# A change to a kernel

A Trainium2 kernel in raw Bass. Each change is traced through the code before it is run; then its result is given, and at the end why.

## The inputs

From the reference program:

~~~python
D_MODEL = 1024
BATCH = 1
SEQ = 512
DEPTH = 1
HEAD_DIM = 64
RWKV_HEADS = 8
RWKV_WIDTH = RWKV_HEADS * HEAD_DIM
DECAY_LORA = 32
AAA_LORA = 32
ATTN_HEADS = 8
ATTN_WIDTH = ATTN_HEADS * HEAD_DIM
MIX_WIDTH = RWKV_WIDTH + ATTN_WIDTH
Q_RANK = 256
KV_RANK = 128
IDX_HEADS = 4
IDX_DIM = 64
TOPK_MAX = 256
Q_BLOCK = 128
NORM_EPS = 1e-6
LN_EPS = 1e-5
GN_EPS = 64e-5
SHIFT_SIZES = [RWKV_WIDTH, RWKV_WIDTH, RWKV_WIDTH, DECAY_LORA, AAA_LORA]
SHIFT_COLS = sum(SHIFT_SIZES)
IN_SIZES = [SHIFT_COLS, RWKV_WIDTH, Q_RANK, KV_RANK, IDX_DIM, IDX_HEADS, ATTN_WIDTH]
IN_COLS = sum(IN_SIZES)
SHIFT_SPLITS = np.cumsum(SHIFT_SIZES)[:-1].tolist()
IN_SPLITS = np.cumsum(IN_SIZES)[:-1].tolist()
D_A = D_MODEL
K_A = 3
D_B = D_MODEL
K_B = 31
N_MEM = 256
N_HEADS = 4
HEAD_DIM_2 = D_MODEL // N_HEADS
D_ATT = N_HEADS * HEAD_DIM_2
N_BRANCH = 3
D_FF = 2816
K_F = 3
EPS = 1e-6
IN_SPLITS_2 = (3 * D_A, 3 * D_A + 2 * D_B, 3 * D_A + 2 * D_B + D_ATT)
_drawn_inputs = setup_inputs
def setup_inputs(seed=0):
    out = dict(first_inputs(seed))
    for name, value in second_inputs(seed + 1).items():
        if name != "x":
            out[name + "_2"] = value
    return out
def setup_inputs(seed=0):
    import zlib
    import numpy as np
    out = dict(_drawn_inputs(seed))
    spreads = {}
    factors = {'k_k': 200.0,
     'gn_b': 5.464,
     'q_norm_g': 4.515,
     'kv_norm_g': 7.221,
     'kidx_g': 4.918,
     'kidx_b': 8.0,
     'norm_mix_g_2': 2.976,
     'norm_mem_g_2': 25.097,
     'b_gate_2': 8.0,
     'conv_b_bias_2': 18.218,
     'ln_b_g_2': 63.256,
     'ln_b_b_2': 64.0,
     'norm_ffn_g_2': 13.893,
     'norm_final_g_2': 22.62,
     'w_up': 2.744,
     'gn_g': 3.164}
    for name, (base, spread) in spreads.items():
        noise = np.random.default_rng([zlib.crc32(name.encode()), seed]).standard_normal(out[name].shape)
        drawn = base * np.exp(spread * noise) if base else spread * noise
        out[name] = __import__('jax').numpy.asarray(drawn.astype(out[name].dtype))
    for name, factor in factors.items():
        out[name] = (out[name] * factor).astype(out[name].dtype)
    return out
~~~

## The kernel

This version passes the check below. Parts that the changes do not touch are left out, as marked.

~~~python
from contextlib import ExitStack
import numpy as np
import concourse.bass as bass
from concourse import mybir
F32 = mybir.dt.float32
F32R = mybir.dt.float32r
ALU = mybir.AluOpType
ACT = mybir.ActivationFunctionType
X_AXIS = mybir.AxisListType.X
P = 128
D = 1024
T = 512
CH = D // P
NT = T // P
HD = 64
# ... lines 16 to 20 left out
FC = FF // P
TOPK = 128
KAPPA = float(np.exp(-0.5))
NORM_EPS, LN_EPS, GN_EPS, EPS2 = 1e-6, 1e-5, 64e-5, 1e-6
# ... lines 25 to 27 left out
BANKS = 8
NQ = NT * NH
BLK = 32
# ... lines 31 to 33 left out
def weight_units():
    units = []
    def add(what, i, pieces, nk=CH, k0=0):
        units.append((what, i, nk, [(at, w, col, n, k0) for at, w, col, n in pieces]))
# ... lines 38 to 40 left out
    for half in range(2):
        for what, col in (("r", C_R), ("k", C_K), ("v", C_V), ("g", C_G)):
            add(what, half, [(0, "w_in", col + 256 * half, 256)])
    for half in range(2):
# ... lines 45 to 79 left out
        for k0, nk in ((0, 8), (8, 8), (16, 6)):
# ... lines 81 to 96 left out
FIRST_POOL_UNIT = 9
# ... lines 98 to 101 left out
def build(nc, dram, out):
    units = weight_units()
    NU = len(units)
    ctx = ExitStack()
    with ctx:
# ... lines 107 to 110 left out
        def sem(name):
            if name not in sems:
                sems[name] = ctx.enter_context(nc.semaphore(name))
            return sems[name]
        w_raw = [at(f"w_raw{s}", 8192 * s, [CH, 256]) for s in range(2)]
        w_hi = [at(f"w_hi{s}", 16384 + 8192 * s, [CH, 256], F32R) for s in range(2)]
        w_lo = [at(f"w_lo{s}", 32768 + 8192 * s, [CH, 256], F32R) for s in range(2)]
        x_res = at("x_res", 49152, [CH, T])
        op_hi = at("op_hi", 81920, [CH, T], F32R)
        op_lo = at("op_lo", 98304, [CH, T], F32R)
        ident = at("ident", 114688, [P])
        ones = at("ones", 115200, [P])
# ... lines 123 to 126 left out
        rs = at("rs", 131456, [T])
# ... lines 128 to 217 left out
        act_hi = at("act_hi", R0, [FC, T], F32R)
        act_lo = at("act_lo", R0 + 45056, [16, T], F32R)
        act_lo2 = at("act_lo2", 65536, [FC - 16, T], F32R)
        sq3 = at("sq3", 81920, [CH, T])
# ... lines 222 to 233 left out
        tok_rs = misc[:, 99:103]
# ... lines 235 to 241 left out
        ps = [ctx.enter_context(nc.psum_tensor(f"bank{b}", [P, T], F32)) for b in range(BANKS)]
        def decay_home(i, j):
            return prep_odd[j][:, 0:T] if i % 2 else prep[j][:, 0:T]
        def pcol(name, i=0):
            c = PARAM_AT[name] + i
            return par[:, c:c + 1]
        full = [sem(f"bank_full{b}") for b in range(BANKS)]
        free = [sem(f"bank_free{b}") for b in range(BANKS)]
        seq = {}
        used = [0] * BANKS
        CONV_BANK = BANKS - 1
        def take(eng, key):
            b, n = seq[key]
            eng.wait_ge(full[b], n + 1)
            return ps[b]
        def evac(ins, key):
            ins.then_inc(free[seq[key][0]], 1)
        def evacuated(eng, key):
            b, n = seq[key]
            eng.wait_ge(free[b], n + 1)
        def filled(eng, key):
            b, n = seq[key]
            eng.wait_ge(full[b], n + 1)
# ... lines 265 to 271 left out
        hi_ready, lo_ready = sem("w_hi_ready"), sem("w_lo_ready")
        def lo_count(u, halves=2):
            return min(u + 1, FIRST_POOL_UNIT) + max(0, 2 * (u - FIRST_POOL_UNIT) + halves)
        unit_last = {}
# ... lines 276 to 278 left out
        def _(pe):
            turn, ring = [0], list(range(BANKS))
            def bank(key):
                b = ring[turn[0] % len(ring)]
                turn[0] += 1
                assert key not in seq, key
                seq[key] = b, used[b]
                used[b] += 1
                if used[b] > 1:
                    pe.wait_ge(free[b], used[b] - 1)
                return ps[b]
            def done(ins, key):
                ins.then_inc(full[seq[key][0]], 1)
            def transposes(key, blocks, rows=P):
                b = bank(key)
                for j, src in enumerate(blocks):
                    mm = nc.tensor.transpose(b[:, j * P:j * P + rows], src, ident[0:rows, 0:rows])
                done(mm, key)
            def sum_chunks(key, sq, n, width, ready):
                b = bank(key)
                for c in range(n):
                    pe.wait_ge(sem(ready), c + 1)
                    mm = nc.tensor.matmul(b[:, 0:width], ones[:, :], sq[:, c, 0:width], start=c == 0, stop=c == n - 1)
                done(mm, key)
            unit = [0]
            def next_unit(what):
                u = unit[0]
                unit[0] += 1
                assert units[u][0] == what, (units[u], what)
                pe.wait_ge(hi_ready, u + 1)
                pe.wait_ge(lo_ready, lo_count(u, 1))
                return u
            def token_sums(key, sq, b=None):
                if b is None:
                    b = bank(key)
                for n, c in enumerate((0, CH - 2, CH - 1)):
                    if n:
                        pe.wait_ge(sem("sq_" + key), c + 1)
                    else:
                        pe.wait_ge(sem("summed_" + key), 1)
                    for t in range(NT):
                        mm = nc.tensor.matmul(b[:, t:t + 1], sq[:, c, t * P:t * P + P], ones[:, 0:1], start=n == 0 and t == 0,
                                              stop=n == 2, skip_group_check=True)
                done(mm, key)
            def spread(key, col, b=None):
                if b is None:
                    b = bank(key)
# ... lines 326 to 337 stand in the diff
                    mm = nc.tensor.matmul(b[:, 0:width], l, xh[:, x0 + k, 0:width], start=False,
                                          stop=stop and k == ks[-1])
                return mm
            def plain(t):
                return lambda k, width: t[:, k, 0:width]
            def unit_tiles(what, i, xh, xl, width=T, tiles=2, ready=None, branch=None, order=range(CH), between=None):
                u = next_unit(what)
                keys = [(what, i, m) if branch is None else (what, branch, i, m) for m in range(tiles)]
# ... lines 346 to 351 left out
                else:
                    bs = [bank(key) for key in keys]
                    for n, k in enumerate(order):
# ... lines 355 to 358 left out
                        for m in range(tiles):
                            mm = tile(bs[m], u, m * P, width, xh, xl, start=n == 0, stop=n == CH - 1, ks=[k])
                            if n == CH - 1:
                                done(mm, keys[m])
                unit_last[u] = keys[-1]
            oh, ol = op_hi, plain(op_lo)
            xh, xl = raw_hi, plain(raw_lo)
            def column_sums(key, squares, rows=slice(0, P)):
                b = bank(key)
                for n, sq in enumerate(squares):
# ... lines 369 to 372 left out
            def raw_unit(what, tiles, at_step):
# ... lines 374 to 376 left out
                bs = [bank((what, 0, m)) for m in range(tiles)]
# ... lines 378 to 384 left out
            def first_step(u, m, k):
                if m == 0:
# ... lines 387 to 389 left out
                    elif k % 2 == 0:
                        pe.wait_ge(lo_ready, u + 1)
            def second_step(u, m, k):
                if (m, k) == (0, 0):
                    pe.wait_ge(sem("w1_lo"), 1)
                elif (m, k) == (0, CH // 2):
                    pe.wait_ge(lo_ready, u + 1)
# ... lines 397 to 403 left out
            def third_step(u, m, k):
                if k == 0:
                    pe.wait_ge(lo_ready, u + 1)
# ... lines 407 to 506 left out
            def scores(p):
                evacuated(pe, ("q", p))
                evacuated(pe, ("k2", p))
                for j, qs in enumerate(((0, 1), (2,), (3,))):
                    bs = [bank(("s", p, odd, j)) for odd in range(2)]
# ... lines 512 to 543 left out
            def strict_upper(i):
                pe.wait_ge(sem("prep_ready"), i + 1)
                pe.wait_ge(sem("bk_decayed"), 2 * i + 1)
                bs = [bank(("U", i, odd)) for odd in range(2)]
# ... lines 548 to 554 left out
                bs = [bank(("D", i, odd)) for odd in range(2)]
                for c in range(NT):
                    for n in range(4):
                        for odd in range(2):
                            rows, ts = slice(HD * odd, HD * odd + HD), slice(c * P + BLK * n, c * P + BLK * n + BLK)
# ... lines 560 to 567 left out
            def value_grams(c):
                cs = chunk(c)
                for i2 in range(2):
                    bs = [bank(("gk", c, odd, i2)) for odd in range(2)]
# ... lines 572 to 609 left out
            def output_gram(c):
                cs = chunk(c)
                bs = [bank(("rb", c, odd)) for odd in range(2)]
# ... lines 613 to 618 left out
            def side_products(half):
                bs = [bank((name, half)) for name in ("zA", "zB")]
# ... lines 621 to 627 left out
            def side_blocks(half):
                evacuated(pe, ("zA", half))
                evacuated(pe, ("zB", half))
                bs = {name: bank((name, half)) for name in ("mA", "mB", "mT")}
                for j in range(16):
                    q, cols = 16 * half + j, slice(BLK * j, BLK * j + BLK)
# ... lines 634 to 749 left out
            for c in range(NT):
                cs = chunk(c)
                if c:
                    evacuated(pe, ("p", c - 1))
                    bs = [bank(("scan_x", c, odd)) for odd in range(2)]
# ... lines 755 to 792 left out
                if c < NT - 1:
                    for i in range(NI):
                        for odd in range(2):
                            f = P * i + HD * odd
                            mm = nc.tensor.matmul(b[head_rows(odd), i * HD:i * HD + HD], tok_b[:, c, f:f + HD],
                                                  us_t[c % 2][odd][:, i * HD:i * HD + HD], start=False, stop=True,
                                                  skip_group_check=True)
# ... lines 800 to 826 left out
            for i in range(4):
                u = next_unit("vm")
                b = bank(("vm", i))
                for t in range(2):
                    o = b[:, t * 256:t * 256 + 256]
                    for k in range(CH):
                        if k == CH // 2:
                            pe.wait_ge(lo_ready, lo_count(u))
# ... lines 835 to 855 left out
            for i in range(4):
                u = next_unit("wout")
                bs = [bank(("wout", i, m)) for m in range(2)]
# ... lines 859 to 933 left out
            def gated(branch):
                operand = f"op2_ready{branch}" if branch < 2 else lambda k: evacuated(pe, ("oc", k // 2, k % 2))
                for i in range(4):
                    if branch < 2 or i:
                        unit_tiles("pg", i, oh, ol, branch=branch)
                    if branch == 0 and i == 2:
                        b = bank("ln_var")
                        for c in range(0, CH, 2):
                            pe.wait_ge(sem("paired_ln"), c // 2 + 1)
                            mm = nc.tensor.matmul(b[:, :], ones[:, :], sq2[:, c, :], start=c == 0, stop=c == CH - 2)
# ... lines 944 to 960 left out
            def conv_bank(key):
                seq[key] = CONV_BANK, used[CONV_BANK]
                used[CONV_BANK] += 1
                pe.wait_ge(free[CONV_BANK], used[CONV_BANK] - 1)
                return ps[CONV_BANK]
            def statistics(k):
                pe.wait_ge(sem("plain_ready"), k + 1)
                if k == 3:
                    token_sums("f", sq_f, conv_bank("f"))
                elif k == CH - 1:
                    pe.wait_ge(sem("tok_f_ready"), 1)
                    spread("rs_f", tok_rs, conv_bank("rs_f"))
            unit_tiles("up", 0, plain_hi, plain(plain_lo), ready=statistics)
            for i in range(1, PLAIN_UNITS):
# ... lines 975 to 980 stand in the diff
                    u = next_unit("down")
                    if bs is None:
# ... lines 983 to 992 stand in the diff
                        mm.then_inc(sem("down_used"), 1)
# ... lines 994 to 1003 stand in the diff
            if key[0] == "down_used":
                eng.wait_ge(sem("down_used"), key[1])
            else:
                filled(eng, key)
        @block.sync
        def _(sp):
            w_d, x_d = dram["w_units"], dram["x"]
            for c in range(0, CH, 2):
                sp.dma_start(w_raw[0][:, c:c + 2, :], w_d[0, :, c:c + 2, :]).then_inc(sem(f"w0_arrived{c // 2}"), 16)
                for n in (c, c + 1):
                    sp.dma_start(x_res[:, n, :], x_d[:, n, :]).then_inc(sem(f"x_arrived{n}"), 16)
            for half in range(2):
                ks = slice(4 * half, 4 * half + 4)
                sp.dma_start(w_raw[1][:, ks, :], w_d[1, :, ks, :]).then_inc(sem(f"w1_arrived{half}"), 16)
            sp.dma_start(par[:, :], dram["params"]).then_inc(sem("par_loaded"), 16)
            def load(u):
                nk, n = units[u][2], unit_cols(u)
                sp.wait_ge(hi_ready, u - 1)
                sp.wait_ge(lo_ready, lo_count(u - 2))
                sp.dma_start(w_raw[u % 2][:, 0:nk, 0:n], w_d[u, :, 0:nk, 0:n]).then_inc(w_arrived[u % 2], 16)
            for u in range(2, first_phase2_unit):
                load(u)
                if u == 2:
                    sp.dma_start(wqi[:, :, :], dram["w_qidx"]).then_inc(sem("wqi_loaded"), 16)
            sp.wait_ge(hi_ready, first_phase2_unit - 1)
            sp.wait_ge(lo_ready, lo_count(first_phase2_unit - 2))
            filled(sp, ("ga", 0, 1))
            dw = sem("dsa_w")
            sp.dma_start(wuk[:, :], dram["w_uk"]).then_inc(dw, 16)
            sp.dma_start(wuq[:, :, :], dram["w_uq"]).then_inc(dw, 16)
            sp.dma_start(wuv[:, :], dram["w_uv"]).then_inc(dw, 16)
            evacuated(sp, ("o", NI - 1))
            filled(sp, ("mT", 1))
# ... lines 1037 to 1049 stand in the diff
            def step(ins):
                steps[0] += 1
                ins.then_inc(sem("pool_steps"), 1)
                pool.wait_ge(sem("pool_steps"), steps[0])
            nc.gpsimd.memset(ones[:, :], 1.0).then_inc(sem("consts"), 1)
            pool.wait_ge(sem("consts"), 1)
            nc.gpsimd.affine_select(out=ident[:, :], in_=ones[:, :], compare_op=ALU.is_equal, fill=0.0, base=0,
                                    pattern=[[-1, P]], channel_multiplier=1).then_inc(sem("consts"), 1)
# ... lines 1058 to 1062 left out
            nc.gpsimd.affine_select(out=mask_ar[:, 0, :], in_=ones[:, :], compare_op=ALU.is_gt, fill=0.0, base=0,
                                    pattern=[[1, P]], channel_multiplier=-1).then_inc(sem("consts"), 1)
            pool.wait_ge(sem("consts"), 4)
            nc.gpsimd.affine_select(out=mask_ar[:, 1, :], in_=ones[:, :], compare_op=ALU.is_ge, fill=0.0, base=0,
# ... lines 1067 to 1078 left out
            def split_lo(u):
                nk = units[u][2]
                pool.wait_ge(hi_ready, u + 1)
                slot_used(pool, u - 2)
                pool.wait_ge(lo_ready, lo_count(u - 1))
                for ks in (slice(0, CH // 2), slice(CH // 2, nk)):
                    nc.gpsimd.tensor_tensor(w_lo[u % 2][:, ks, :], w_raw[u % 2][:, ks, :],
                                            w_hi[u % 2][:, ks, :].bitcast(F32), ALU.subtract).then_inc(lo_ready, 1)
            for u in range(FIRST_POOL_UNIT, first_phase2_unit):
                split_lo(u)
            for i in range(NI):
# ... lines 1090 to 1096 left out
                filled(pool, ("bonus", i))
# ... lines 1098 to 1113 left out
            grams_masked(1)
            filled(pool, ("o", NI - 1))
            nc.gpsimd.memset(inv[:, :, :], 0.0).then_inc(sem("zeroed"), 1)
            for u in range(first_phase2_unit, NU):
                if u == first_phase2_unit:
                    filled(pool, ("yv", NT - 1, 1))
                elif u == first_phase2_unit + 1:
# ... lines 1121 to 1129 stand in the diff
            split = [0]
            def split_hi(upto):
                while split[0] <= min(upto, NU - 1):
                    u = split[0]
                    split[0] += 1
                    nk = units[u][2]
                    act.wait_ge(w_arrived[u % 2], raw_count[u])
# ... lines 1137 to 1139 left out
                    A(w_hi[u % 2][:, 0:nk, 0:n], w_raw[u % 2][:, 0:nk, 0:n], ACT.Copy).then_inc(hi_ready, 1)
            roots = [0]
            def root(t=rs[:, :], done="rs_ready"):
                if done == "rs_ready":
                    roots[0] += 1
                    act.wait_ge(sem("var_ready"), roots[0])
                else:
                    act.wait_ge(sem(done.replace("ready", "var")), 1)
                A(t, t, ACT.Sqrt).then_inc(sem(done), 1)
# ... lines 1149 to 1151 left out
            A(misc[:, 127:128], ones[:, 0:1], ACT.Sqrt)
            act.wait_ge(sem("gain_loaded"), 16)
            for c in range(CH):
                if c % 2 == 0:
                    act.wait_ge(sem(f"w0_arrived{c // 2}"), 16)
                    ins = A(w_hi[0][:, c:c + 2, :], w_raw[0][:, c:c + 2, :], ACT.Copy)
                    ins.then_inc(sem("w0_hi") if c < CH - 2 else hi_ready, 1)
                act.wait_ge(sem(f"x_arrived{c}"), 16)
                A(raw_hi[:, c, :], x_res[:, c, :], ACT.Copy, scale=gain[:, c:c + 1]).then_inc(sem("x0_hi"), 1)
            def input_squares(first, last):
                for c in range(first, last):
                    A(sq_x[:, c, :], x_res[:, c, :], ACT.Square).then_inc(sem("sq_x"), 1)
            input_squares(0, 3)
            for half in range(2):
                ks = slice(4 * half, 4 * half + 4)
                act.wait_ge(sem(f"w1_arrived{half}"), 16)
                A(w_hi[1][:, ks, :], w_raw[1][:, ks, :], ACT.Copy).then_inc(hi_ready if half else sem("w1_hi"), 1)
# ... lines 1169 to 1178 left out
            for m in range(2):
                evacuated(act, ("qd", 0, m))
                A(prep[m][:, 0:T], qd[:, m, :], ACT.Square).then_inc(sem("sq_q"), 1)
            hi_chunks((2, 3), "xn")
            evacuated(act, ("kvi", 0, 0))
            A(prep[2][:, 0:T], ckv[:, :], ACT.Square).then_inc(sem("sq_kv"), 1)
# ... lines 1185 to 1194 left out
            A(prep[3][:, 0:T], kidx[:, :], ACT.Square).then_inc(sem("ki_sq"), 1)
# ... lines 1196 to 1212 left out
            for half in range(2):
# ... lines 1214 to 1228 left out
                for i in (2 * half, 2 * half + 1):
                    evacuated(act, ("k", half, i - 2 * half))
                    A(kk_sq[:, i, :], kt[:, i, :], ACT.Square, scale=pcol("k_k", i)).then_inc(sem("kk_sq"), 1)
# ... lines 1232 to 1238 left out
            def decay_and_rate(i):
# ... lines 1240 to 1249 left out
                A(rs[:, :], decay_home(i, 1), ACT.Identity, scale=half_ka[:, i:i + 1], bias=omka[:, i:i + 1]).then_inc(sem("rate_ready"), 1)
# ... lines 1251 to 1370 left out
            for t in range(2):
                A(sq_mem[:, :], mem_tok[:, t, :], ACT.Square, accum_out=rs_mem[:, t:t + 1]).then_inc(sem("mem_sq"), 1)
# ... lines 1373 to 1390 left out
            for k in range(CH):
                b = take(act, ("memT", k - k % 2))[:, MEM * (k % 2):MEM * (k % 2) + MEM]
                A(memn_hi[:, k, :], b, ACT.Copy, scale=pcol("norm_mem_g_2", k)).then_inc(sem("memn_hi"), 1)
# ... lines 1394 to 1396 left out
            for n in range(2):
                cs = slice(4 * n, 4 * n + 4)
                act.dma_start(x_res[:, cs, :], dram["x"][:, cs, :]).then_inc(sem("x_res_loaded"), 16)
            for i in range(NI):
                evacuated(act, ("gn_mean", i))
                A(sq_gn[:, i, :], y_scan[:, i, :], ACT.Square).then_inc(sem("gn_sq"), 1)
# ... lines 1403 to 1416 left out
            A(gn_tok[:, :], gn_tok[:, :], ACT.Sqrt).then_inc(sem("gn_tok_ready"), 1)
# ... lines 1418 to 1425 left out
            for i in range(4):
# ... lines 1427 to 1431 left out
                for c in (2 * i, 2 * i + 1):
                    evacuated(act, ("wout", i, c % 2))
                    A(sq2[:, c, :], x_res[:, c, :], ACT.Square).then_inc(sem("sq_y"), 1)
# ... lines 1435 to 1437 left out
            def mixed_hi(c):
                act.wait_ge(sem("mixn_scaled"), c + 1)
                A(op_hi[:, c, :], ps[MIX_BANKS[c % 2]][:, :], ACT.Copy).then_inc(sem("mixn_hi"), 1)
# ... lines 1441 to 1483 left out
            def gate_steps(branch, before):
                for i in range(4):
# ... lines 1486 to 1498 left out
                    if branch == 0 and i == 1:
                        evacuated(act, "ln_mean")
                        for c in range(CH):
                            A(sq2[:, c, :], conv_b[:, c, :], ACT.Square).then_inc(sem("sq_ln"), 1)
            def ln_sigmoids(first, last):
                for c in range(first, last):
                    act.wait_ge(sem("ln_scaled"), c + 1)
                    A(tmp[1][:, 0:T], tmp[0][:, 0:T], ACT.Sigmoid, bias=pcol("ln_b_b_2", c)).then_inc(sem("ln_sig"), 1)
# ... lines 1507 to 1513 left out
            for i in range(8):
# ... lines 1515 to 1517 left out
                filled(act, ("cv", i, 1))
# ... lines 1519 to 1521 left out
            for i in range(4):
                filled(act, ("wo2", i, 1))
                after_unit()
                if i == 2:
                    A(misc[:, 127:128], ones[:, 0:1], ACT.Sqrt)
                for c in (2 * i, 2 * i + 1):
                    evacuated(act, ("wo2", i, c % 2))
                    A(plain_hi[:, c, :], x_res[:, c, :], ACT.Copy, scale=pcol("norm_ffn_g_2", c)).then_inc(sem("plain_hi"), 1)
                    A(sq_f[:, c, :], x_res[:, c, :], ACT.Square).then_inc(sem("sq_f"), 1)
            root(tok_rs, "tok_f_ready")
# ... lines 1532 to 1535 left out
            for i in range(FC):
                for m in range(2):
                    if i >= 2:
                        act.wait_ge(sem("act_ready"), i - 1)
                    if i < PLAIN_UNITS:
                        act.wait_ge(sem("up_scaled"), 2 * i + m + 1)
                    A(conv_f[i % 2][m][:, 0:T], take(act, ("up", i, m))[:, :], ACT.Copy,
                      scale=pcol("conv_ffn_w_2", 4 * FC + FC * m + i)).then_inc(sem("tap_ready"), 1)
                if i == PLAIN_UNITS or i > PLAIN_UNITS + 1:
                    after_unit()
                evacuated(act, ("up", i, 0))
                A(sig_f[i % 2][:, 0:T], conv_f[i % 2][0][:, 0:T], ACT.Sigmoid).then_inc(sem("cg_sig"), 1)
# ... lines 1548 to 1564 stand in the diff
            steps = [0]
            def link(ins):
                steps[0] += 1
                ins.then_inc(sem("dve_steps"), 1)
                dve.wait_ge(sem("dve_steps"), steps[0])
            split = [0]
            def split_lo(upto):
                while split[0] <= min(upto, FIRST_POOL_UNIT - 1):
                    u = split[0]
                    split[0] += 1
                    nk = units[u][2]
# ... lines 1576 to 1579 left out
                    V.tensor_tensor(w_lo[u % 2][:, 0:nk, 0:n], w_raw[u % 2][:, 0:nk, 0:n],
                                    w_hi[u % 2][:, 0:nk, 0:n].bitcast(F32), ALU.subtract).then_inc(lo_ready, 1)
            roots = [0]
            def variance(key, width, scale, eps):
                b = take(dve, key)
                evac(V.tensor_scalar(rs[:, 0:width], b[:, 0:width], scale, eps, ALU.mult, ALU.add), key)
                evacuated(dve, key)
                V.reciprocal(rs[:, 0:width], rs[:, 0:width]).then_inc(sem("var_ready"), 1)
                roots[0] += 1
                dve.wait_ge(sem("rs_ready"), roots[0])
            def parts(src, hi, lo, name):
                link(V.tensor_copy(hi, src))
                V.tensor_tensor(lo, src, hi.bitcast(F32), ALU.subtract).then_inc(sem(name), 1)
            def normed_chunk(src, gain, c, width, r, hi, lo, name):
                t = tmp[c % 2][:, 0:width]
                link(V.scalar_tensor_tensor(t, src[:, c, 0:width], pcol(gain, c), r[:, 0:width], ALU.mult, ALU.mult))
                parts(t, hi[:, c, 0:width], lo[:, c, 0:width], name)
            def scaled_chunk(gain, c, r, name):
                ins = V.scalar_tensor_tensor(tmp[c % 2][:, 0:T], x_res[:, c, :], pcol(gain, c), r[:, :], ALU.mult, ALU.mult)
                ins.then_inc(sem(name + "_scaled"), 1)
                return ins
            def release(key):
                dve.sem_inc(free[seq[key][0]], 1)
# ... lines 1603 to 1609 left out
            def input_sum(first, last):
                for c in range(first, last):
                    dve.wait_ge(sem("sq_x"), c + 1)
                    ins = V.tensor_tensor(sq_x[:, 0, :], sq_x[:, 0, :], sq_x[:, c, :], ALU.add)
# ... lines 1614 to 1617 left out
            for c in range(CH):
                if c % 2 == 0:
                    dve.wait_ge(*((sem("w0_hi"), c // 2 + 1) if c < CH - 2 else (hi_ready, 1)))
                    first_lo(0, slice(c, c + 2)).then_inc(sem("w0_lo") if c < CH - 2 else lo_ready, 1)
# ... lines 1622 to 1624 left out
            for half in range(2):
                dve.wait_ge(*((hi_ready, 2) if half else (sem("w1_hi"), 1)))
                first_lo(1, slice(4 * half, 4 * half + 4)).then_inc(lo_ready if half else sem("w1_lo"), 1)
# ... lines 1628 to 1645 left out
            def token_root(key, t, scale, eps, name):
                evac(V.tensor_scalar(t, take(dve, key)[:, 0:NT], scale, eps, ALU.mult, ALU.add), key)
                evacuated(dve, key)
                V.reciprocal(t, t).then_inc(sem(name + "_var"), 1)
# ... lines 1650 to 1668 left out
            V.tensor_tensor(prep[3][:, 0:T], take(dve, ("wa", 0, 0))[:, :], rs[:, :], ALU.mult).then_inc(sem("wa_scaled"), 1)
# ... lines 1670 to 1684 left out
            for m in range(2):
                evacuated(dve, ("qd", 0, m))
                ins = V.scalar_tensor_tensor(qd[:, m, :], qd[:, m, :], pcol("q_norm_g", m), b[:, :], ALU.mult, ALU.mult)
# ... lines 1688 to 1695 left out
            def index_keys():
# ... lines 1697 to 1700 left out
                V.tensor_scalar(kidx[:, :], kidx[:, :], pcol("kidx_b"), None, ALU.add).then_inc(sem("kidx_ready"), 1)
# ... lines 1702 to 1706 left out
            def index_scores(qt):
                w = P * (qt + 1)
                s = score[:, qt, 0:w]
                for h in range(4):
# ... lines 1711 to 1713 left out
                    if h:
                        ins = V.scalar_tensor_tensor(s, r, wi, s, ALU.mult, ALU.add)
# ... lines 1716 to 1802 left out
            V.reciprocal(kk_tok[:, :], kk_tok[:, :]).then_inc(sem("kk_tok_ready"), 1)
# ... lines 1804 to 1835 left out
            def probs(p):
                dve.wait_ge(sem("exp_ready"), 2 * NT * (p + 1))
                V.reciprocal(inv_mass[p % 2], mass[p % 2]).then_inc(sem("mass_inverted"), 1)
# ... lines 1839 to 1934 left out
            V.reciprocal(rs_mem, rs_mem).then_inc(sem("var_ready"), 1)
# ... lines 1936 to 1940 left out
            for c in range(NT):
# ... lines 1942 to 1949 left out
                if c < NT - 1:
# ... lines 1951 to 1955 left out
                    ins = V.tensor_tensor(state[(c + 1) % 2][:, :, :], b, f.unsqueeze(2).to_broadcast([P, NI, HD]), ALU.mult)
# ... lines 1957 to 1959 left out
            for k in range(CH):
                b = take(dve, ("memT", k - k % 2))[:, MEM * (k % 2):MEM * (k % 2) + MEM]
                dve.wait_ge(sem("memn_hi"), k - k % 2 + 2)
                ins = V.scalar_tensor_tensor(memn_lo[:, k, :], b, pcol("norm_mem_g_2", k), memn_hi[:, k, :].bitcast(F32),
# ... lines 1964 to 1978 left out
            V.reciprocal(gn_tok[:, :], gn_tok[:, :]).then_inc(sem("gn_tok_var"), 1)
# ... lines 1980 to 2004 left out
            def sum_squares(key, sq, i):
                dve.wait_ge(sem("sq_" + key), 2 * i + 2)
                for c in (2 * i, 2 * i + 1):
                    if c:
                        ins = V.tensor_tensor(sq[:, 0, :], sq[:, 0, :], sq[:, c, :], ALU.add)
                        if c == CH - 3:
                            ins.then_inc(sem("summed_" + key), 1)
                        else:
                            link(ins)
            def token_variance(key, scale, eps):
                b = take(dve, key)
                ins = V.tensor_scalar(tok_rs, b[:, 0:NT], scale, eps, ALU.mult, ALU.add)
                evac(ins, key)
                evacuated(dve, key)
                return V.reciprocal(tok_rs, tok_rs)
# ... lines 2020 to 2035 left out
            V.reciprocal(tok_mix, tok_mix).then_inc(sem("tok_mix_var"), 1)
            dve.wait_ge(sem("tok_mix_ready"), 1)
            V.tensor_tensor(tok_mix, tok_mix, tok_rs, ALU.mult).then_inc(sem("tok_both_ready"), 1)
# ... lines 2039 to 2068 left out
            def conv_taps(n):
                for _ in range(n):
# ... lines 2071 to 2075 left out
                    if k == 0:
# ... lines 2077 to 2079 left out
                        else:
                            dve.wait_ge(free[CONV_BANK], seq["conv"][1])
                        ins = V.tensor_scalar(y, pad[:, 0:T], pcol("conv_b_w_2", i), pcol("conv_b_bias_2", i), ALU.mult, ALU.add)
                    else:
                        to = conv_b[:, i, :] if k == KB - 1 else y
                        ins = V.scalar_tensor_tensor(to, pad[:, k:k + T], pcol("conv_b_w_2", 8 * k + i), y, ALU.mult, ALU.add)
# ... lines 2086 to 2112 left out
            def mem_out(h):
                for d in range(2):
# ... lines 2115 to 2117 left out
                    ins = V.tensor_tensor(op2_lo[:, 2 * h + d, :], b[:, :], hi.bitcast(F32), ALU.subtract)
# ... lines 2119 to 2139 left out
            def gate_steps(branch):
                for i in range(4):
# ... lines 2142 to 2169 left out
                    if branch == 0 and i == 1:
                        b = take(dve, "ln_mean")
                        for c in range(CH):
                            ins = V.scalar_tensor_tensor(conv_b[:, c, :], b[:, :], -1.0 / D, conv_b[:, c, :], ALU.mult, ALU.add)
# ... lines 2174 to 2222 left out
            token_variance("f", 1.0 / D, EPS2).then_inc(sem("tok_f_var"), 1)
            r_f = take(dve, "rs_f")
            link(V.tensor_copy(rs[:, :], r_f[:, :]))
# ... lines 2226 to 2231 left out
            for i in range(FC):
                for m in range(2):
                    b, y = take(dve, ("up", i, m)), conv_f[i % 2][m]
                    if i < PLAIN_UNITS:
                        V.tensor_tensor(b[:, :], b[:, :], rs[:, :], ALU.mult).then_inc(sem("up_scaled"), 1)
                    dve.wait_ge(sem("tap_ready"), 2 * i + m + 1)
                    for back in (1, 2):
                        w = pcol("conv_ffn_w_2", 2 * FC * (2 - back) + FC * m + i)
                        ins = V.scalar_tensor_tensor(y[:, back:T], b[:, 0:T - back], w, y[:, back:T], ALU.mult, ALU.add)
                        if back == 1:
                            link(ins)
                    evac(ins, ("up", i, m))
                g, y = sig_f[i % 2][:, 0:T], conv_f[i % 2]
                dve.wait_ge(sem("cg_sig"), i + 1)
                link(V.tensor_tensor(g, g, y[0][:, 0:T], ALU.mult))
                evacuated(dve, ("up", i, 1))
# ... lines 2248 to 2265 stand in the diff
        at = PARAM_AT[name]
        if name.startswith("mu_"):
            j = ("mu_r", "mu_k", "mu_v", "mu_wa").index(name)
            a = inputs["mu_shift"][0, 512 * j:512 * j + (512 if j < 3 else 64)].reshape(n, -1)
            cols[at:at + n, 0:a.shape[1]] = a
        elif name in ("kidx_g", "kidx_b"):
            cols[at, 0:HD] = cols[at, HD:P] = inputs[name][0]
        elif name in ("conv_a_w_2", "conv_b_w_2", "conv_ffn_w_2"):
            cols[at:at + n] = inputs[name][0].reshape(n, P)
        else:
            cols[at:at + n] = inputs[name].reshape(n, P)
    return cols.T
def unit_blocks(inputs):
    units = weight_units()
    blocks = np.zeros((len(units), P, CH, 256), np.float32)
    for u, (_, _, nk, pieces) in enumerate(units):
        for at, w, col, n, k0 in pieces:
            blocks[u, :, 0:nk, at:at + n] = inputs[w][0, k0 * P:(k0 + nk) * P, col:col + n].reshape(nk, P, n).transpose(1, 0, 2)
# ... lines 2284 to 2310 left out
~~~

## The check

Each version is built for the chip and then run in the instruction-level simulator with its race detector on. The run must end, and the outputs must be finite and agree with the reference within bounds. A version can fail by a data race, a semaphore race, a deadlock, NaN or inf, wrong values, a read of memory that it has not written, or a refusal by the build. The simulator fills memory that was never written with NaN and refuses most reads of bytes that still belong to an earlier tile. The race detector takes semaphore waits and drains, with what follows from them, as order. Queue order serves between TensorE's matmuls and transposes, except in the row-tile case below; on another engine it does not order a compute instruction's write after an earlier compute instruction's read, whatever the distance. It also counts as data races, when nothing orders them, two engines on one PSUM bank and 32-partition quadrant, reads included; two matmuls from different row tiles of one tiling mode into one bank and quadrant; and two Pool instructions in which different Q7 cores both read or both write the same 16 partitions, the cores being counted from each operand's start partition. A wait on an engine's compute instruction covers its earlier compute instructions. Most reads of SBUF or PSUM bytes last written under another tensor's name are refused, padding included.

## Change 1, to the kernel above

~~~diff
--- before.py
+++ after.py
@@ -326,12 +326,14 @@
                 for t in range(NT):
                     mm = nc.tensor.matmul(b[:, t * P:t * P + P], col[:, t:t + 1].to_broadcast([P, P]), ident[:, :], start=True, stop=True)
                 done(mm, key)
+            def lo_arrived(u, k):
+                if k == CH // 2 and u >= FIRST_POOL_UNIT:
+                    pe.wait_ge(lo_ready, lo_count(u))
             def tile(b, u, col, width, xh, xl, x0=0, start=True, stop=True, ks=None):
                 wh, wl, nk = w_hi[u % 2], w_lo[u % 2], units[u][2]
                 ks = range(nk) if ks is None else ks
                 for k in ks:
-                    if k == CH // 2 and u >= FIRST_POOL_UNIT:
-                        pe.wait_ge(lo_ready, lo_count(u))
+                    lo_arrived(u, k)
                     h, l = wh[:, k, col:col + P], wl[:, k, col:col + P]
                     nc.tensor.matmul(b[:, 0:width], h, xh[:, x0 + k, 0:width], start=start and k == ks[0], stop=False)
                     nc.tensor.matmul(b[:, 0:width], h, xl(x0 + k, width), start=False, stop=False)
@@ -975,6 +977,47 @@
                 unit_tiles("up", i, plain_hi, plain(plain_lo))
             for i in range(PLAIN_UNITS, FC):
                 unit_tiles("up", i, oh, ol, ready=None if i > PLAIN_UNITS else "ffn_ready")
+            def final_sums(half):
+                b = bank(("fin", half))
+                for n, c in enumerate((0, CH - 2, CH - 1)):
+                    if n:
+                        pe.wait_ge(sem("sq_last"), 2 * half + n)
+                    elif half == 0:
+                        pe.wait_ge(sem("summed_fin"), 1)
+                    for t in (2 * half, 2 * half + 1):
+                        mm = nc.tensor.matmul(b[:, t:t + 1], sq3[:, c, t * P:t * P + P], ones[:, 0:1], start=n == 0 and t == 2 * half,
+                                              stop=n == 2, skip_group_check=True)
+                done(mm, ("fin", half))
+            def final_spread(half):
+                pe.wait_ge(sem("tok_fin_ready"), half + 1)
+                for copy in range(2):
+                    b = bank(("rs_fin", half, copy))
+                    for t in (2 * half, 2 * half + 1):
+                        mm = nc.tensor.matmul(b[:, t * P:t * P + P], tok_rs[:, t:t + 1].to_broadcast([P, P]), ident[:, :],
+                                              start=True, stop=True)
+                    done(mm, ("rs_fin", half, copy))
+            def last_unit(u, bs):
+                wh, wl, ks = w_hi[u % 2], w_lo[u % 2], range(units[u][2])
+                def columns(half, m, which):
+                    cols = slice(half * T // 2, half * T // 2 + T // 2)
+                    o = (late if half else bs)[m][:, cols]
+                    for k in which:
+                        h, l = wh[:, k, m * P:m * P + P], wl[:, k, m * P:m * P + P]
+                        if half == 0 and m == 0:
+                            lo_arrived(u, k)
+                        first, last = half == 1 and k == ks[0], half == 0 or k == ks[-1]
+                        nc.tensor.matmul(o, h, act_hi[:, 16 + k, cols], start=first, stop=half == 0, skip_group_check=True)
+                        nc.tensor.matmul(o, h, act_lo2[:, k, cols], start=False, stop=half == 0, skip_group_check=True)
+                        mm = nc.tensor.matmul(o, l, act_hi[:, 16 + k, cols], start=False, stop=last, skip_group_check=True)
+                    return mm
+                late = [bank(("down_late", m)) for m in range(2)]
+                for m in range(2):
+                    done(columns(0, m, ks), ("down", 3, m))
+                done(columns(1, 0, ks), ("down_late", 0))
+                final_sums(0)
+                columns(1, 1, ks[0:3])
+                final_spread(0)
+                done(columns(1, 1, ks[3:]), ("down_late", 1))
             for i in range(4):
                 bs = None
                 for k0 in (0, 8, 16):
@@ -983,10 +1026,14 @@
                         bs = [bank(("down", i, m)) for m in range(2)]
                     if i == 0:
                         pe.wait_ge(sem("act_ready"), k0 + units[u][2])
+                    if (i, k0) == (3, 16):
+                        unit_last[u] = ("down_late", 1)
+                        last_unit(u, bs)
+                        continue
                     for m in range(2):
                         mm = tile(bs[m], u, m * P, T, act_hi,
                                   lambda k, w: act_lo[:, k, 0:w] if k < 16 else act_lo2[:, k - 16, 0:w],
-                                  x0=k0, start=k0 == 0, stop=k0 == 16)
+                                  x0=k0, start=k0 == 0, stop=k0 == (8 if i == 3 else 16))
                         if k0 == 16:
                             done(mm, ("down", i, m))
                     if k0 < 16:
@@ -994,10 +1041,8 @@
                         unit_last[u] = ("down_used", 2 * i + k0 // 8 + 1)
                     else:
                         unit_last[u] = ("down", i, 1)
-            token_sums("fin", sq3)
-            pe.wait_ge(sem("tok_fin_ready"), 1)
-            spread("rs_fin", tok_rs)
-            spread("rs_fin2", tok_rs)
+            final_sums(1)
+            final_spread(1)
             assert unit[0] == NU
         def slot_used(eng, u):
             key = unit_last[u]
@@ -1037,13 +1082,15 @@
             sp.dma_start(mem_tok[:, :, :], dram["mem_2"][0].rearrange("(t p) d -> p t d", p=P)).then_inc(sem("mem_loaded"), 16)
             for u in range(first_phase2_unit, NU):
                 load(u)
-            for c in (1, 2, 3, 4, 5, 0, 6, 7):
-                if c == 0:
-                    sp.wait_ge(sem("fin_pool"), 1)
-                else:
-                    sp.wait_ge(sem("fin_ready"), c)
-                sp.dma_start(out[:, c, :], x_res[:, c, :]).then_inc(sem("stored"), 16)
-            sp.wait_ge(sem("stored"), 16 * CH)
+            for half in range(2):
+                cols = slice(half * T // 2, half * T // 2 + T // 2)
+                for c in (1, 2, 3, 4, 5, 0, 6, 7):
+                    if c == 0:
+                        sp.wait_ge(sem("fin_pool"), half + 1)
+                    else:
+                        sp.wait_ge(sem("fin_ready"), (CH - 1) * half + c)
+                    sp.dma_start(out[:, c, cols], x_res[:, c, cols]).then_inc(sem("stored"), 16)
+            sp.wait_ge(sem("stored"), 16 * 2 * CH)
         @block.gpsimd
         def _(pool):
             steps = [0]
@@ -1121,9 +1168,11 @@
                     for odd in range(2):
                         evacuated(pool, ("scan_x", NT - 1, odd))
                 split_lo(u)
-            pool.wait_ge(sem("rs_fin_copied"), 1)
             pool.wait_ge(sem("fin_gained"), 1)
-            nc.gpsimd.tensor_tensor(x_res[:, 0, :], x_res[:, 0, :], rs[:, :], ALU.mult).then_inc(sem("fin_pool"), 1)
+            for half in range(2):
+                cols = slice(half * T // 2, half * T // 2 + T // 2)
+                pool.wait_ge(sem("rs_fin_copied"), half + 1)
+                nc.gpsimd.tensor_tensor(x_res[:, 0, cols], x_res[:, 0, cols], rs[:, cols], ALU.mult).then_inc(sem("fin_pool"), 1)
         @block.scalar
         def _(act):
             A = nc.scalar.activation
@@ -1548,17 +1597,36 @@
                 if i == 0:
                     after_unit()
             for i in range(4):
-                for n in range(3):
+                for n in range(3 if i < 3 else 1):
                     slot_used(act, u)
                     after_unit()
                 if i == 2:
                     A(misc[:, 127:128], ones[:, 0:1], ACT.Sqrt)
-                for c in (2 * i, 2 * i + 1):
-                    evacuated(act, ("down", i, c % 2))
-                    A(sq3[:, c, :], x_res[:, c, :], ACT.Square).then_inc(sem("sq_fin"), 1)
-            root(tok_rs, "tok_fin_ready")
+                if i < 3:
+                    for c in (2 * i, 2 * i + 1):
+                        evacuated(act, ("down", i, c % 2))
+                        A(sq3[:, c, :], x_res[:, c, :], ACT.Square).then_inc(sem("sq_fin"), 1)
+            evacuated(act, ("down", 0, 0))
             A(x_res[:, 0, :], x_res[:, 0, :], ACT.Copy, scale=pcol("norm_final_g_2", 0)).then_inc(sem("fin_gained"), 1)
-            A(rs[:, :], take(act, "rs_fin2")[:, :], ACT.Copy).then_inc(sem("rs_fin_copied"), 1)
+            def last_squares(half, m):
+                cols = slice(half * T // 2, half * T // 2 + T // 2)
+                evacuated(act, ("down_late", m) if half else ("down", 3, m))
+                A(sq3[:, CH - 2 + m, cols], x_res[:, CH - 2 + m, cols], ACT.Square).then_inc(sem("sq_last"), 1)
+            def final_root(half):
+                ts = slice(2 * half, 2 * half + 2)
+                act.wait_ge(sem("tok_fin_var"), half + 1)
+                A(tok_rs[:, ts], tok_rs[:, ts], ACT.Sqrt).then_inc(sem("tok_fin_ready"), 1)
+            def final_copy(half):
+                cols = slice(half * T // 2, half * T // 2 + T // 2)
+                A(rs[:, cols], take(act, ("rs_fin", half, 1))[:, cols], ACT.Copy).then_inc(sem("rs_fin_copied"), 1)
+            last_squares(0, 0)
+            last_squares(0, 1)
+            last_squares(1, 0)
+            final_root(0)
+            final_copy(0)
+            last_squares(1, 1)
+            final_root(1)
+            final_copy(1)
         @block.vector
         def _(dve):
             V = nc.vector
@@ -2248,18 +2316,43 @@
                 link(V.tensor_tensor(g, g, y[1][:, 0:T], ALU.mult))
                 lo = act_lo[:, i, :] if i < 16 else act_lo2[:, i - 16, :]
                 parts(g, act_hi[:, i, :], lo, "act_ready")
-            for i in range(4):
+            for i in range(3):
                 if i:
                     sum_squares("fin", sq3, i - 1)
                 residual("down", i)
-            for i in range(4):
+            sum_squares("fin", sq3, 2)
+            def last_residual(half, m):
+                key, cols = (("down_late", m), slice(T // 2, T)) if half else (("down", 3, m), slice(0, T))
+                b = take(dve, key)
+                if half:
+                    evacuated(dve, ("down", 3, m))
+                x = x_res[:, CH - 2 + m, cols]
+                evac(V.tensor_tensor(x, b[:, cols], x, ALU.add), key)
+            def final_variance(half):
+                ts = slice(2 * half, 2 * half + 2)
+                b = take(dve, ("fin", half))
+                link(V.tensor_scalar(tok_rs[:, ts], b[:, ts], 1.0 / D, EPS2, ALU.mult, ALU.add))
+                V.reciprocal(tok_rs[:, ts], tok_rs[:, ts]).then_inc(sem("tok_fin_var"), 1)
+            def final_scaled(half, first, last):
+                cols = slice(half * T // 2, half * T // 2 + T // 2)
+                r = take(dve, ("rs_fin", half, 0))
+                for c in range(first, last):
+                    V.scalar_tensor_tensor(x_res[:, c, cols], x_res[:, c, cols], pcol("norm_final_g_2", c), r[:, cols], ALU.mult,
+                                           ALU.mult).then_inc(sem("fin_ready"), 1)
+            for i in range(3):
                 for m in range(2):
                     evacuated(dve, ("down", i, m))
-            token_variance("fin", 1.0 / D, EPS2).then_inc(sem("tok_fin_var"), 1)
-            r_fin = take(dve, "rs_fin")
-            for c in range(1, CH):
-                V.scalar_tensor_tensor(x_res[:, c, :], x_res[:, c, :], pcol("norm_final_g_2", c), r_fin[:, :], ALU.mult, ALU.mult)\
-                    .then_inc(sem("fin_ready"), 1)
+            last_residual(0, 0)
+            last_residual(0, 1)
+            last_residual(1, 0)
+            final_variance(0)
+            final_scaled(0, 1, 4)
+            last_residual(1, 1)
+            final_scaled(0, 4, CH)
+            final_variance(1)
+            for m in range(2):
+                evacuated(dve, ("down_late", m))
+            final_scaled(1, 1, CH)
 def parameter_columns(inputs):
     cols = np.zeros((PARAM_COLS, P), np.float32)
     for name, n in PARAM_ROWS:
~~~

### Trace

1. The diff in order.
   - PE: the lo wait in `tile` moves into `lo_arrived`.
   - PE: `final_sums`, `final_spread` and `last_unit` are added. They touch banks ("down",3,m), ("down_late",m), ("fin",half), ("rs_fin",half,copy), `sq3`, `tok_rs`, and the semaphores sq_last, summed_fin, tok_fin_ready.
   - PE: the unit (3,16) goes to `last_unit`, and `stop` becomes k0==8 for i=3.
   - SP: stores go by token half, and the stored target is 256.
   - Pool: chunk 0 is scaled in two halves.
   - ACT: the last `after_unit` calls are cut to 10, fin_gained moves earlier, and squares, roots and copies go by half.
   - DVE: residuals, variance and scaling go by half.

2. `lo_arrived`. It has the same condition, k==4 and u>=9. In `last_unit`, nk is 6 and it is called for half 0, m 0, before the k=4 matmul that uses `l`. `next_unit` has waited `lo_count(u, 1)`, which covers k 0..3. Pool splits 0:4 and then 4:6. Every later column set follows on PE.

3. Values of the last unit. For i=3 the units k0=0 and 8 accumulate all 512 columns into bs[m], closing with stop at k0=8. `columns(0, m, ks)` adds k 16..21 to columns 0:256 with start=False. The PSUM page of the Trainium skill says such a matmul adds where the bit is set, and it was set by the earlier units in that bank.
   - For half 1, `late[m][:, 256:512]` starts at k=0 with start=True and takes only k 16..21.
   - `last_residual(0, m)` uses cols 0:T, so it also adds the partial of columns 256:512. `last_residual(1, m)` adds the late part. The sum is complete, once.
   - `columns(1, 1, ks[0:3])` and then `ks[3:]`: `ks[0]` is the outer range's 0, so k=3 does not restart. Stop comes at k=5.

4. Bank conflicts. Does PE write bs[m] while DVE reads it? After `done(columns(0, m, ks), ("down", 3, m))` PE writes only late banks, the sums and the spreads. The late banks are separate from bs[m], and a sum or spread that falls on a used bank waits for its `free[b]` in `bank`.

5. Bank ring. `final_variance` no longer calls `evac` on ("fin", half), nor does anything free rs_fin. Can a later `bank` wait for that? From d30=t the order is d31 t+1, late t+2 and t+3, fin0 t+4, rs00 t+5, rs01 t+6, fin1 t+7, rs10 t+8, rs11 t+9.
   - With 8 ring banks, rs10 and rs11 fall on d30 and d31, both evacuated by `last_residual`. With 7, fin1, rs10 and rs11 fall on d30, d31 and late 0, all evacuated. With 6 it also closes.
   - Only a ring of 5 would put rs11 on fin0. Lines that alter `ring` are left out. The separate `CONV_BANK` suggests 7 or 8 here.

6. Deadlock walk. PE finishes down 3,0 and 3,1. DVE runs residuals (0,0) and (0,1), and ACT squares both, so sq_last=2. PE does late 0, then `final_sums(0)`, which needs summed_fin from `sum_squares("fin", sq3, 2)` (c=5=CH-3, present) and sq_last 1, 2.
   - DVE does residual (1,0) and variance 0. ACT does square (1,0) and root 0, so tok_fin_ready=1. PE has issued three k of late 1, then spreads.
   - DVE scales chunks 1..3 and ACT copies. PE finishes late 1, DVE runs residual (1,1), and ACT squares it, giving sq_last=4.
   - `final_sums(1)` waits 3 and 4, root 1 gives tok_fin_ready=2, and the last spread follows. No cycle.

7. ACT's in-place `A(x_res[:, 0, :], ...)` moved up. The check does not let the ACT queue order this write after the earlier Square that reads x_res chunk 0. What closes it? The new `evacuated(act, ("down", 0, 0))` covers only DVE's write. However DVE, at i=1, runs `sum_squares("fin", sq3, 0)`, which waits sq_fin>=2, before `residual("down", 1)`. ACT waits for that residual through `evacuated(act, ("down", 1, 0))`. So the Square precedes the write.

8. `x_res` halves. ACT squares chunk 6 columns 0:256 while residual (1,0) writes 256:512: disjoint.
   - `final_scaled(0, 4, CH)` writes chunks 6 and 7, columns 0:256. DVE has waited ("down",3,0) and ("down",3,1) inside the two half-1 residuals. ACT's squares precede tok_fin_ready, which PE waited for before filling rs_fin.
   - Half 1 is scaled after the `down_late` waits and after root 1, which follows square (1,1).
   - Chunks 1..5 are covered by the `range(3)` waits and by sq_fin>=6.

9. `tok_rs` and `rs`. Columns 0:2 and 2:4 are separate throughout. The reciprocal follows `link`, Sqrt waits tok_fin_var half+1, and PE waits tok_fin_ready half+1. `rs[:, cols]` is written by ACT and read by Pool after rs_fin_copied half+1. The old readers of rs, in the up phase, finished long before through act_ready and down.

10. `sq3`. Chunks 6 and 7 are written in both halves by `last_squares` before PE reads them, by the sq_last counts. PE reads columns 0:256 while ACT writes 256:512. `final_sums` starts at t=0 or t=2 only. The second column finds its bit clear and overwrites, and its later matmuls add.

11. Counts. fin_ready runs 1..7, then 8..14; SP waits 7*half+c. Chunk 0 waits fin_pool 1, then 2. There are sixteen stores of 16 each, 256, waited for only as a total. All these increments have one source per semaphore, DMA completions aside.

12. ACT `after_unit` is called 10 times in place of 12. If `u` is aligned with unit down(i,n), the tenth call follows unit NU-3 and splits NU-1, the last one needed. The body of `after_unit` and lines 1532 to 1535 are left out. The two dropped calls belong to units with no successor in their slot.

13. Weighing. No printed line yields a fault. The riskiest new access is the early in-place scaling of x_res chunk 0, closed by the sq_fin wait in `sum_squares` before `residual("down", 1)`. Second is the unfreed fin bank, harmless for a ring of six or more. The forecast is a pass, with some doubt for the unseen ring and `after_unit`.

Verdict before the run: it passes the check (chance of passing: 82 in 100).

### Result

The version passed the check. It also gave the right result on a Trainium2 chip.

## Why change 1 passed

A near version failed with a data race:

~~~text
PsumBankConflict: PSUM bank conflict (core 0): DVE READ(bank2) and the earlier PE WRITE(bank2) both use PSUM bank 2, partitions 0-31, and nothing orders them: the earlier instruction is PE instruction #6503 and engine DVE is only synchronized with PE instructions through #6484.
Prior Instruction I-7985 :  PE Matmult out=[dt.float32@bank2_set+256:[[512, 128], [1, 256]]] in=[dt.float32r@act_hi_178_set+8448:[[11264, 128], [1, 256]], dt.float32r@w_hi0_51_set:[[2048, 128], [1, 128]]] start_tensor_calc=False stop_tensor_calc=True tile_size=(128, 128) tile_position=(0, 0) 
[cut]
~~~

From that version to this one (the hunks that bear on the fault; 4 others are left out):

~~~diff
--- before.py
+++ after.py
@@ -1001,20 +1001,22 @@
                 def columns(half, m, which):
                     cols = slice(half * T // 2, half * T // 2 + T // 2)
-                    o = bs[m][:, cols]
+                    o = (late if half else bs)[m][:, cols]
                     for k in which:
                         h, l = wh[:, k, m * P:m * P + P], wl[:, k, m * P:m * P + P]
                         if half == 0 and m == 0:
                             lo_arrived(u, k)
-                        nc.tensor.matmul(o, h, act_hi[:, 16 + k, cols], start=False, stop=True, skip_group_check=True)
-                        nc.tensor.matmul(o, h, act_lo2[:, k, cols], start=False, stop=True, skip_group_check=True)
-                        mm = nc.tensor.matmul(o, l, act_hi[:, 16 + k, cols], start=False, stop=True, skip_group_check=True)
+                        first, last = half == 1 and k == ks[0], half == 0 or k == ks[-1]
+                        nc.tensor.matmul(o, h, act_hi[:, 16 + k, cols], start=first, stop=half == 0, skip_group_check=True)
+                        nc.tensor.matmul(o, h, act_lo2[:, k, cols], start=False, stop=half == 0, skip_group_check=True)
+                        mm = nc.tensor.matmul(o, l, act_hi[:, 16 + k, cols], start=False, stop=last, skip_group_check=True)
                     return mm
+                late = [bank(("down_late", m)) for m in range(2)]
                 for m in range(2):
-                    columns(0, m, ks).then_inc(sem("down_half"), 1)
-                done(columns(1, 0, ks), ("down", 3, 0))
+                    done(columns(0, m, ks), ("down", 3, m))
+                done(columns(1, 0, ks), ("down_late", 0))
                 final_sums(0)
                 columns(1, 1, ks[0:3])
                 final_spread(0)
-                done(columns(1, 1, ks[3:]), ("down", 3, 1))
+                done(columns(1, 1, ks[3:]), ("down_late", 1))
             for i in range(4):
                 bs = None
@@ -2321,12 +2323,10 @@
             sum_squares("fin", sq3, 2)
             def last_residual(half, m):
-                cols = slice(half * T // 2, half * T // 2 + T // 2)
-                b, n = seq[("down", 3, m)]
+                key, cols = (("down_late", m), slice(T // 2, T)) if half else (("down", 3, m), slice(0, T))
+                b = take(dve, key)
                 if half:
-                    filled(dve, ("down", 3, m))
-                else:
-                    dve.wait_ge(sem("down_half"), m + 1)
+                    evacuated(dve, ("down", 3, m))
                 x = x_res[:, CH - 2 + m, cols]
-                V.tensor_tensor(x, ps[b][:, cols], x, ALU.add).then_inc(sem("last_added"), 1)
+                evac(V.tensor_tensor(x, b[:, cols], x, ALU.add), key)
             def final_variance(half):
                 ts = slice(2 * half, 2 * half + 2)
~~~

The place most easily broken was PSUM sharing: DVE takes the first token half of down unit 3 while PE still computes the second. In `columns`, `o = (late if half else bs)[m][:, cols]` sends half 1 to another bank, and `done(columns(0, m, ks), ("down", 3, m))` comes after the last write of bs[m]. DVE's `take(dve, key)` waits for that. `last_residual(0, m)` reads `slice(0, T)`, collecting the older partial sums of columns 256:512; the late bank supplies k 16..21.

The near version kept `o = bs[m][:, cols]` and let DVE start at `dve.wait_ge(sem("down_half"), m + 1)`. Its message shows PE #6503 writing bank2+256 from act_hi+8448 = 16*512+256: half 1, m 0, k 0. DVE knew PE only through #6484. With 18 matmuls in each `columns` call over six k, #6484 ends half 0 of m 0 and #6503 opens half 1. The DVE reader is likely `last_residual(0, 0)`; the message does not name the line.

The rule, in the PSUM skill page and the message, is that two engines conflict per bank and 32-partition quadrant; disjoint columns do not help.

The trace in hindsight. The forecast was right. Step 4 decided it: it asks about PE writing a bank that DVE reads and closes with the separate late banks.

Step 4 has a false phrase, "PE writes only late banks, the sums and the spreads": after `done` for m=0 PE still issues 18 matmuls into bs[1], a different bank, so the conclusion stands.

Step 13 ranked the x_res chunk 0 scaling first; the near version broke at the shared down bank.

Steps 5 and 12 rested on left-out lines (`ring`, `after_unit`). The pass shows that this ring did not block on the unfreed banks and that ten `after_unit` calls were enough.

To carry over. When an output tile is split so that another engine reads its first columns while matmuls still write the rest, check that the two parts lie in different PSUM banks, or that the read waits for the last matmul into the bank, or that the remaining matmuls wait for the read; disjoint columns of one bank and quadrant still collide when nothing orders them.
